# A change to a kernel

A Trainium2 kernel in Tile. Each change is traced through the code before it is run; then its result is given, and at the end why.

## The inputs

From the reference program:

~~~python
D_MODEL = 1024
BATCH = 1
SEQ = 1024
DEPTH = 1
HEAD_DIM = 64
A_Q_HEADS = 8
A_KV_HEADS = 2
A_WIDTH = A_Q_HEADS * HEAD_DIM
A_KV_WIDTH = A_KV_HEADS * HEAD_DIM
WINDOW = 128
BLOCK = 128
B_WIDTH = 256
B_BLOCKS = 4
B_BLOCK_DIM = B_WIDTH // B_BLOCKS
CONV_WIDTH = 4
LRU_C = 8.0
C_HEADS = 4
C_WIDTH = C_HEADS * HEAD_DIM
DECAY_RANK = 32
AICL_RANK = 32
VRES_RANK = 16
C_SHIFT_WIDTH = 3 * C_WIDTH + DECAY_RANK + AICL_RANK
GN_EPS = 64e-5
D_MIX = A_WIDTH + B_WIDTH + C_WIDTH
SPLIT_SIZES = (A_WIDTH, A_KV_WIDTH, A_KV_WIDTH, A_WIDTH,
               B_WIDTH, B_WIDTH,
               C_SHIFT_WIDTH, C_WIDTH)
D_IN = sum(SPLIT_SIZES)
LN_EPS = 1e-5
ALPHA = (2 * DEPTH) ** 0.25
BETA = (8 * DEPTH) ** -0.25
_first_inputs = first_inputs
_narrow_inputs = first_inputs
DEPTH_2 = 2
N_A = DEPTH_2 // 2
N_B = DEPTH_2 - N_A
N_META = 16
POOL_WINDOWS = (2, 4, 8, 16)
N_POOL_GROUPS = len(POOL_WINDOWS)
POOL_GROUP_DIM = D_MODEL // N_POOL_GROUPS
N_HEADS = 8
QK_NOPE_DIM = 128
def setup_inputs(seed=0):
    out = dict(first_inputs(seed))
    for name, value in second_inputs(seed + 1).items():
        if name != "x":
            out[name + "_2"] = value
    return out
def setup_inputs(seed=0):
    import zlib
    import numpy as np
    out = dict(_drawn_inputs(seed))
    spreads = {}
    factors = {'attn_sinks': 3.326,
     'meta_tokens_2': 3.48,
     'a_norm_2': 3.158,
     'a_scale_2': 3.119,
     'b_norm_2': 8.0,
     'b_q_norm_2': 8.0,
     'kv_norm_2': 8.0,
     'kv_lat_norm_2': 8.0,
     'router_g_bias_2': 22.047,
     'router_e_bias_2': 6.861}
    for name, (base, spread) in spreads.items():
        noise = np.random.default_rng([zlib.crc32(name.encode()), seed]).standard_normal(out[name].shape)
        drawn = base * np.exp(spread * noise) if base else spread * noise
        out[name] = __import__('jax').numpy.asarray(drawn.astype(out[name].dtype))
    for name, factor in factors.items():
        out[name] = (out[name] * factor).astype(out[name].dtype)
    return out
~~~

## The kernel

This version passes the check below. Parts that the changes do not touch are left out, as marked.

~~~python
import itertools
import numpy as np
from contextlib import ExitStack
import concourse.bacc as bacc
import concourse.bass as bass
import concourse.tile as tile
from concourse import mybir
from concourse._compat import with_exitstack
from concourse.bass_utils import run_bass_kernel_spmd
F32 = mybir.dt.float32
F32R = mybir.dt.float32r
BF16 = mybir.dt.bfloat16
I32 = mybir.dt.int32
AF = mybir.ActivationFunctionType
ALU = mybir.AluOpType
AX = mybir.AxisListType
PSUM = bass.MemoryType.PSUM
DRAM = bass.MemoryType.DRAM
D = 1024
S = 1024
NMETA = 16
L = S + NMETA
NT = 9
NE = 32
FE = 256
BIG = 1048576.0
EPS = 1e-6
def rows_of(i):
    return NMETA if i == 0 else 128
def tok0(i):
    return 0 if i == 0 else NMETA + 128 * (i - 1)
# ... lines 32 to 38 stand in the diff
    c = {}
    c["ident"] = np.eye(128, dtype=f)
    c["upper"] = (p[:, None] < p[None, :]).astype(f)
    tok = np.zeros((128, 2, NT), f)
    for i in range(NT):
        tok[:, 0, i] = tok0(i) + p + 1
        tok[:, 1, i] = tok0(i) + p + 1 - NMETA
    c["tok1"] = tok.reshape(128, 2 * NT)
    valid = np.ones((128, 2, NT), f)
    valid[NMETA:, 0, 0] = 0
    valid[:, 1, 0] = 0
    c["valid"] = valid.reshape(128, 2 * NT)
    c["iota"] = np.broadcast_to(p.astype(f), (128, 128)).copy()
    return {"ident": c["ident"], "base": np.concatenate([c[n] for n, _ in BASE_CONST], 1)}
def packed(a):
    cols = lambda x: x.reshape(-1, 128).T
    v = {}
# ... lines 56 to 62 stand in the diff
    v["sink"] = np.broadcast_to(a["attn_sinks"][0], (128, 8))
    o = {"vec": np.ascontiguousarray(np.concatenate([v[n] for n, _ in VECTORS], 1))}
    gw = np.zeros((128, 2, 2, 128), np.float32)
    for g, n in enumerate(("lru_wa", "lru_wx")):
        for b in range(4):
            r = slice((b % 2) * 64, (b % 2) * 64 + 64)
            gw[r, g, b // 2, r] = a[n][0, b]
    o["gw"] = gw
    w2 = np.stack([a["rwkv_w2"][0], a["rwkv_a2"][0]], 1)
    o["w2"] = np.ascontiguousarray(np.concatenate([w2] * 3, 0))
    return o
def moe_rows(lay):
    return (L, 0) if lay == 0 else (S, NMETA)
class Ctx:
    pass
def setup(K, ctx, cst):
    nc, tc = K.nc, K.tc
    K.const = ctx.enter_context(tc.tile_pool(name="const", bufs=1))
    K.small = K.moec = K.work = K.wring = None
    K.dram = ctx.enter_context(tc.tile_pool(name="dram", bufs=1, space=DRAM))
    K.ident = K.const.tile([128, 128], F32, name="ident")
    nc.scalar.dma_start(K.ident, cst["ident"])
    vec = K.const.tile([128, sum(n for _, n in VECTORS)], F32, name="vec")
    nc.scalar.dma_start(vec, K.A["vec"])
    K.vec = {}
    o = 0
    for name, n in VECTORS:
        K.vec[name] = vec[:, o:o + n]
        o += n
    K.vec["conv_w"] = K.vec["conv_w"].rearrange("p (q w) -> p q w", q=2)
# ... lines 93 to 98 left out
    K.upper_b = K.const.tile([128, 128], BF16, name="upper_b")
    nc.vector.tensor_copy(K.upper_b, K.upper)
    K.ones_b = K.const.tile([128, 128], BF16, name="ones_b")
    nc.vector.memset(K.ones_b, 1.0)
    K.mhalf = K.const.tile([128, 1], F32, name="mhalf")
    nc.vector.memset(K.mhalf, -0.5)
    K.rank8 = K.const.tile([128, 8], F32, name="rank8")
    nc.vector.tensor_scalar(K.rank8, K.iota[:, 0:8], -1.0, 8.0, op0=ALU.mult, op1=ALU.add)
    K.rank4 = K.rank8[:, 4:8]
    K.hn_d = [K.dram.tile([moe_rows(l)[0], D], F32, name=f"hn_d{l}") for l in range(2)]
    K.y_d = [K.dram.tile([2 * moe_rows(l)[0], D], F32, name=f"y_d{l}") for l in range(2)]
CH = 32
NCH = S // CH
HC = 0.5 * float(np.exp(-0.5))
# ... lines 113 to 115 left out
def first_constants():
# ... lines 117 to 120 left out
    sm = np.ones((128, 256), f)
    sm[:, ::CH] = 0
    c["scanm"] = sm
# ... lines 124 to 142 left out
def split(nc, src, hi, lo, scale=None):
    if scale is None:
        nc.scalar.activation(hi, src, AF.Copy)
    else:
        nc.scalar.activation(hi, src, AF.Copy, scale=scale)
    if scale is None:
        nc.vector.tensor_tensor(lo, src, hi.bitcast(F32), op=ALU.subtract)
    else:
        nc.vector.scalar_tensor_tensor(lo, src, scale, hi.bitcast(F32), op0=ALU.mult, op1=ALU.subtract)
class First:
    def __init__(f, K, cst):
        f.K = K
        nc, tc, A = K.nc, K.tc, K.A
        f.nc, f.tc, f.A = nc, tc, A
# ... lines 157 to 165 left out
        v = f.v = K.vec
# ... lines 167 to 172 left out
        nc.scalar.activation(sp[:, 0, :], sp[:, 0, :], AF.Exp, scale=-1.0)
# ... lines 174 to 185 left out
    def load_x(f):
        nc, K = f.nc, f.K
        f.xT = (f.arena[:, 0:8192].rearrange("p (j t) -> p j t", j=8).bitcast(F32R),
                f.arena[:, 8192:16384].rearrange("p (j t) -> p j t", j=8).bitcast(F32R))
        for i in range(8):
            x = f.io.tile([128, D], F32, name="x_in", tag="x_in", bufs=2)
            nc.sync.dma_start(x, f.A["x"][0, i * 128:(i + 1) * 128, :])
            for a in range(2):
                tp = f.ps.tile([128, 4, 128], F32, name="tpx", tag=("tpp", "yt")[a])
# ... lines 195 to 198 left out
    def mtile(f, cols, sink, eng=None):
        nc, K = f.nc, f.K
        m = sum(n for _, n in cols)
        raw = f.wp.tile([128, 8, 128], F32, name="wraw", tag="wraw", bufs=1)
# ... lines 203 to 218 left out
        nc, K, v = f.nc, f.K, f.v
# ... lines 220 to 226 left out
            nc.vector.scalar_tensor_tensor(xs[:m], d[:m], v["mu"][:m, mucol:mucol + 1], cs[:m, 1:S + 1], op0=ALU.mult,
                                           op1=ALU.add)
# ... lines 229 to 243 left out
    def low_rank(f, B, x3):
        nc, v = f.nc, f.v
        w3 = B.tile([96, 2, 256], F32R, name="w3", bufs=1)
        raw = B.tile([96, 2, 256], F32, name="w2", bufs=1)
# ... lines 248 to 263 left out
    def prep(f, P, u):
        nc, K, v = f.nc, f.K, f.v
        ts = slice(u * 256, (u + 1) * 256)
        W = [128, 2, 256]
        T = lambda n, b=1: P.tile(W, F32, name="p_" + n, tag="p_" + n, bufs=b)
# ... lines 269 to 278 left out
        tt, stt, gt = nc.vector.tensor_tensor, nc.vector.scalar_tensor_tensor, nc.gpsimd.tensor_tensor
# ... lines 280 to 287 left out
        tt(kk, kk, sq, op=ALU.mult)
        t = P.tile(W, F32, name="p_t", tag="p_w", bufs=3)
        stt(t, a, -1.0, bc("rwkv_ka"), op0=ALU.add, op1=ALU.mult)
        stt(k, t, 1.0, k, op0=ALU.add, op1=ALU.mult)
        tt(a, kk, a, op=ALU.mult)
        gt(t, r, bc("rwkv_rk"), op=ALU.mult)
        gt(t, t, k, op=ALU.mult)
# ... lines 295 to 297 left out
        stt(fl(bon), ps, 0.5, fl(vv), op0=ALU.mult, op1=ALU.mult)
# ... lines 299 to 303 left out
        gt(sg, Ls, sg, op=ALU.subtract)
        nc.scalar.activation(e, sg, AF.Exp, scale=-HC)
# ... lines 306 to 308 left out
        nc.scalar.activation(e2, Ls, AF.Exp, scale=-HC)
        nc.gpsimd.tensor_copy(f.pc[:, :, u * 8:(u + 1) * 8], e2[:, :, CH - 1::CH])
        gt(r, r, e2, op=ALU.mult)
        nc.scalar.dma_start(dr(f.d_op, 3, 4)[:, 0], r)
        e3 = P.tile(W, F32, name="p_e3", tag="p_w", bufs=3)
        nc.scalar.activation(e3, Ls, AF.Exp, scale=HC)
        tt(a, a, e3, op=ALU.mult)
        nc.scalar.dma_start(dr(f.d_op, 0, 1)[:, 0], a)
        gt(k, k, e3, op=ALU.mult)
# ... lines 318 to 355 left out
    def chain_load(f, R, g):
# ... lines 357 to 359 left out
        sh = lambda i: f.d_op[i, :, ts].rearrange("(q p) t -> p q t", p=128)
# ... lines 361 to 383 left out
    def chain(f, R, g, c, L):
        nc, K, v = f.nc, f.K, f.v
        bk, ar, vb, zb = f.bk[g % 2]
        ars, bon, yall = L
        if True:
            st = f.ps.tile([128, 512], F32, name="rs", tag="rs")
# ... lines 390 to 401 left out
            X = R.tile([128, 2, 64], F32, name="X", tag="X", bufs=2)
# ... lines 403 to 438 left out
    def chain_out(f, R, g, L):
        nc, K, v = f.nc, f.K, f.v
        ars, bon, yall = L
        ts = slice(g * 128, (g + 1) * 128)
        W = [128, 4, 64]
# ... lines 444 to 446 left out
        nc.vector.tensor_tensor(yall, yall, mean.to_broadcast(W), op=ALU.subtract)
# ... lines 448 to 453 left out
        nc.vector.tensor_tensor(yall, yall, var.to_broadcast(W), op=ALU.mult)
# ... lines 455 to 466 left out
    def gate(f, cols, m, eng=None):
        nc = f.nc
        def sink(h, ps):
# ... lines 470 to 473 left out
    def lru(f, P):
        nc, K, v = f.nc, f.K, f.v
        stt = nc.vector.scalar_tensor_tensor
        gw = P.tile([128, 2, 2, 128], F32, name="gw", bufs=1)
        nc.scalar.dma_start(gw, f.A["gw"])
        for q in range(2):
# ... lines 480 to 484 left out
            for h in range(2):
                t0 = h * 512
                T = lambda n, b=1: P.tile([128, 512], F32, name="u_" + n, tag="u_" + n, bufs=b)
# ... lines 488 to 513 left out
    def swa_kv(f, P):
        nc, K = f.nc, f.K
# ... lines 516 to 518 left out
        def vsink(h, ps):
            t = f.wp.tile([128, 512], F32, name="vch", tag="st", bufs=1)
            nc.scalar.activation(t, ps, AF.Copy)
            tp = f.ps.tile([128, 4, 128], F32, name="tpv", tag="tpp")
# ... lines 523 to 531 left out
    def swa_block(f, P, m, n, qT):
        nc, K, v = f.nc, f.K, f.v
# ... lines 534 to 537 left out
        sm = P.tile([128, 5, 2], F32, name="sm", tag="sm", bufs=3)
        for g in range(2):
# ... lines 540 to 544 left out
            nc.vector.tensor_tensor_reduce(s[:, g, k0:], sc[:, g, k0:], f.cst["maskw"][:, k0:], 1.0, v["sink"][:, hd:hd + 1],
                                           ALU.add, ALU.max, sm[:, 0, g:g + 1])
        sk = v["sink"][:, m::4]
        nc.vector.tensor_tensor(sm[:, 1, :], sk, sm[:, 0, :], op=ALU.subtract)
        nc.vector.tensor_scalar(sm[:, 0, :], sm[:, 0, :], -1.0, None, op0=ALU.mult)
        nc.scalar.activation(sm[:, 1, :], sm[:, 1, :], AF.Exp)
        for g in range(2):
            nc.scalar.activation(s[:, g, k0:], s[:, g, k0:], AF.Exp, bias=sm[:, 0, g:g + 1], accum_out=sm[:, 2, g:g + 1])
        nc.vector.tensor_tensor(sm[:, 2, :], sm[:, 2, :], sm[:, 1, :], op=ALU.add)
        nc.vector.reciprocal(sm[:, 3, :], sm[:, 2, :])
        tp = f.ps.tile([128, 2, 2, 128], F32, name="tpp", tag="tpp")
        b0 = k0 // 128
        for g in range(2):
            for b in range(b0, 2):
                nc.tensor.transpose(tp[:, g, b, :], s[:, g, b * 128:(b + 1) * 128], K.ident)
        pT = P.tile([128, 2, 2, 128], F32, name="pT", tag="pT", bufs=2)
        nc.scalar.activation(pT[:, :, b0:], tp[:, :, b0:], AF.Copy)
# ... lines 562 to 568 left out
        nc.vector.tensor_tensor(ob, o, sm[:, 3, :, None].to_broadcast([128, 2, 64]), op=ALU.mult)
        nc.tensor.transpose(f.oo[:, 1, n % 2], ob.rearrange("p g d -> p (g d)"), K.ident)
# ... lines 571 to 573 left out
    def out_weights(f):
# ... lines 575 to 577 left out
        for j in range(8):
            raw = f.wp.tile([128, D], F32, name="woraw", tag="wraw", bufs=1)
            if j < 4:
                nc.sync.dma_start(raw[0:64], wo[j * 64:j * 64 + 64, :])
                nc.sync.dma_start(raw[64:128], wo[256 + j * 64:256 + j * 64 + 64, :])
            else:
                nc.sync.dma_start(raw, wo[j * 128:(j + 1) * 128, :])
            split(nc, raw, f.whi[:, j, :], f.wlo[:, j, :])
    def out_proj(f, P, h):
        nc, K, A = f.nc, f.K, f.A
        whi, wlo = f.whi, f.wlo
        g = P.tile([128, 2, D], F32, name="lng", bufs=1)
        nc.scalar.dma_start(g[:, 0, :], A["ln_g"][0][None, :].to_broadcast([128, D]))
        nc.scalar.dma_start(g[:, 1, :], A["ln_b"][0][None, :].to_broadcast([128, D]))
        for i in range(8):
# ... lines 593 to 597 left out
            for c in range(2):
                cs = slice(c * 512, c * 512 + 512)
                ps = f.ps.tile([128, 512], F32, name="po", tag="acc", bufs=2)
# ... lines 601 to 610 left out
            nc.vector.tensor_scalar(x, x, mv[:, 0:1], mv[:, 3:4], op0=ALU.subtract, op1=ALU.mult)
            nc.gpsimd.tensor_tensor(x, x, g[:, 0, :], op=ALU.mult)
            nc.gpsimd.tensor_tensor(x, x, g[:, 1, :], op=ALU.add)
    def run(f, ctx):
        nc, tc, K = f.nc, f.tc, f.K
        with ExitStack() as st:
# ... lines 617 to 622 left out
            f.pc = yp.tile([128, 2, NCH], F32, name="pc", bufs=1)
            gates = [([(C_GB + q * 128, 128)], 4 + q) for q in range(2)] + [([(C_GC + q * 128, 128)], 6 + q) for q in range(2)]
            gates += [([(C_GA + m * 64, 64), (C_GA + 256 + m * 64, 64)], m) for m in range(4)]
            with pool("bk", "right") as R0:
                f.chain_init(R0)
                with pool("Dp") as Dp:
                    with pool("B") as B:
                        f.io = B
                        f.load_x()
                        f.c_cols(B)
# ... lines 633 to 637 left out
                    for cols, m in gates[:2]:
                        f.gate(cols, m, nc.gpsimd)
                    f.lru(Dp)
                for cols, m in gates[2:4]:
                    f.gate(cols, m, nc.gpsimd)
                with pool("Ep", "right") as P, pool("Fp") as R:
                    prev = None
                    for g in range(8):
                        L = f.chain_load(R, g)
                        for c in range(4):
                            f.chain(R, g, c, L)
                            if prev and c == 1:
                                f.chain_out(R, g - 1, prev)
                        prev = L
                    f.chain_out(R, 7, prev)
                    f.swa_kv(P)
                    for m in range(4):
                        f.gate(*gates[4 + m])
# ... lines 656 to 660 left out
            h = [hp.tile([128, D], F32, name=f"h{i}") for i in range(NT)]
            with pool("Op") as P:
                f.out_proj(P, h)
        return h
def first_max(K, v, n, rank, out, tag):
    nc = K.nc
    m = K.small.tile([128, NT, 1], F32, name="fm", tag=tag + "m", bufs=1)
    nc.vector.tensor_reduce(m, v, AX.X, ALU.max)
    eq = K.small.tile([128, NT, n], F32, name="fe", tag=tag + "e", bufs=1)
    nc.vector.tensor_tensor(eq, v, m.to_broadcast([128, NT, n]), op=ALU.is_equal)
    nc.vector.tensor_tensor(eq, eq, rank[:, None, :].to_broadcast([128, NT, n]), op=ALU.mult)
    k = K.small.tile([128, NT, 1], F32, name="fk", tag=tag + "k", bufs=1)
    nc.vector.tensor_reduce(k, eq, AX.X, ALU.max)
    nc.vector.tensor_tensor(out, eq, k.to_broadcast([128, NT, n]), op=ALU.is_equal)
    return m
# ... lines 676 to 683 stand in the diff
    g = P.tile([128, D], F32, name="fg", bufs=1)
    nc.scalar.dma_start(g, A["ffn_norm_2"][lay][None, :].to_broadcast([128, D]))
    lg = K.moec.tile([128, NT, 36], F32, name="lg", bufs=1)
    nc.vector.memset(lg[:, 0, :], 0.0)
    return wr, rb, g, lg
def moe_front(K, lay, P, i, x, C):
    nc = K.nc
# ... lines 691 to 781 stand in the diff
    nc.vector.tensor_scalar(z, ps[:, 0:64], 0.0, BIG, op0=ALU.is_equal, op1=ALU.mult)
    tab = P.tile([128, 2, 32], I32, name="tab", bufs=1)
    nc.vector.scalar_tensor_tensor(tab.rearrange("p a e -> p (a e)"), ps[:, 0:64], -1.0, z, op0=ALU.add, op1=ALU.add)
# ... lines 785 to 791 stand in the diff
        pats = ("(p j) f -> p j f", "(j p) d -> p j d")
    else:
        ws = [A[n][lay][bass.ds(e, 1)] for n in ("w_gate_2", "w_up_2", "w_down_2")]
        pats = ("o (p j) f -> p (o j) f", "o (j p) d -> p (o j) d")
    for q in range(2):
        nc.sync.dma_start(gu[:, q], ws[q].rearrange(pats[0], j=8))
    nc.sync.dma_start(wd, ws[2].rearrange(pats[1], j=2))
    return gu, wd
def halves(K, src):
    r = []
    for n in ("whi", "wlo"):
        t = K.work.tile([128, 1024], F32R, name=n, tag=n, bufs=4)
        r.append(t.rearrange("p (a b c) -> p a b c", a=src.shape[1], b=src.shape[2]))
    split(K.nc, src, r[0], r[1])
    return r
def expert(K, lay, w, src, dst, xg, y_d):
    nc = K.nc
    gu, wd = w
    nc.gpsimd.indirect_dma_start(out=xg, out_offset=None, in_=K.hn_d[lay],
                                 in_offset=bass.IndirectOffsetOnAxis(ap=src, axis=0),
                                 bounds_check=moe_rows(lay)[0] - 1, oob_is_err=False)
    xT = [K.work.tile([128, 8, 128], F32R, name=n, tag=n, bufs=2) for n in ("xThi", "xTlo")]
    for a in range(2):
        tp = K.ps_t.tile([128, 4, 128], F32, name="tp", tag="tp")
        for j in range(4):
            nc.tensor.transpose(tp[:, j, :], xg[:, (4 * a + j) * 128:(4 * a + j + 1) * 128], K.ident)
        split(nc, tp, xT[0][:, 4 * a:4 * a + 4, :], xT[1][:, 4 * a:4 * a + 4, :])
    pg = K.ps_m.tile([128, 2, FE], F32, name="pg", tag="pg")
    for b in range(4):
        hi, lo = halves(K, gu[:, :, 2 * b:2 * b + 2, :])
        for i in range(2):
            j = 2 * b + i
            mm3(nc, pg, (xT[0][:, j, :], xT[1][:, j, :]), (hi[:, :, i, :], lo[:, :, i, :]), start=j == 0, stop=j == 7)
    sg = K.work.tile([128, FE], F32, name="sg", tag="sg", bufs=2)
    nc.scalar.activation(sg, pg[:, 0, :], AF.Silu)
    hh = K.work.tile([128, FE], F32, name="hh", tag="hh", bufs=2)
    nc.vector.tensor_tensor(hh, sg, pg[:, 1, :], op=ALU.mult)
    th = K.ps_a.tile([128, 4, 128], F32, name="th", tag="acc")
    for j in range(2):
        nc.tensor.transpose(th[:, j, :], hh[:, j * 128:(j + 1) * 128], K.ident)
    hT = [K.work.tile([128, 2, 128], F32R, name=n, tag=n, bufs=2) for n in ("hhhi", "hhlo")]
    split(nc, th[:, 0:2, :], hT[0], hT[1])
    y = K.work.tile([128, D], F32, name="ye", tag="ye", bufs=2)
    py = K.ps_m.tile([128, 2, 512], F32, name="py", tag="py", bufs=1)
    for j in range(2):
        hi, lo = halves(K, wd[:, j:j + 1, :].rearrange("p o (q d) -> p o q d", q=2))
        for q in range(2):
            mm3(nc, py[:, q], (hT[0][:, j, :], hT[1][:, j, :]), (hi[:, 0, q, :], lo[:, 0, q, :]), start=j == 0, stop=j == 1)
    nc.scalar.activation(y, py.rearrange("p q d -> p (q d)"), AF.Copy)
    st = nc.gpsimd.indirect_dma_start(out=y_d, out_offset=bass.IndirectOffsetOnAxis(ap=dst, axis=0),
                                      in_=y, in_offset=None, bounds_check=2 * moe_rows(lay)[0] - 1, oob_is_err=False)
# ... lines 843 to 867 stand in the diff
    y_d = K.y_d[lay]
    n = moe_rows(lay)
    yv = y_d.rearrange("(j t) d -> t j d", j=2)
    for i in range(lay, NT):
        r = rows_of(i)
        y = P.tile([128, 2, D], F32, name="yc", tag="yc", bufs=K.ybufs)
        t0 = tok0(i) - n[1]
        nc.sync.dma_start(y[:r], yv[t0:t0 + r])
        for j in range(2):
            nc.vector.scalar_tensor_tensor(h[i][:r], y[:r, j], gate[:r, i, j:j + 1], h[i][:r], op0=ALU.mult, op1=ALU.add)
        yield i
def moe_more(K, lay, R, y_d):
    nc, tc = K.nc, K.tc
    n = nc.values_load(R["cnt"][0:1, 0:1], min_val=0, max_val=L)
    with tc.If(n > 128):
        nblk = (n + 127) // 128
        with K.pool("mov") as K.small:
            pos = K.small.tile([128, 2, NT], F32, name="pos2", bufs=1)
            nc.vector.tensor_copy(pos, R["pos"])
            with tc.For_i(1, nblk, 1) as b:
                nc.vector.tensor_scalar(pos, pos, -128.0, None, op0=ALU.add)
                tab = slot_table(K, R, pos, K.small)
                with tc.For_i(0, NE, 1) as e:
                    K.scat = []
                    w = load_expert(K, lay, e)
                    sd = K.small.tile([128, 2], I32, name="sd", bufs=1)
                    nc.vector.tensor_copy(sd[:, 0:1], tab[:, 0, bass.ds(e, 1)])
                    nc.vector.tensor_copy(sd[:, 1:2], tab[:, 1, bass.ds(e, 1)])
                    expert(K, lay, w, sd[:, 0:1], sd[:, 1:2], K.xg[0], y_d)
WIN = (2, 4, 8, 16)
ASCALE = float((128 + 64) ** -0.5)
def second_constants():
# ... lines 900 to 919 left out
    pos = np.arange(L).astype(f)
    inv = (np.float64(10000.0) ** (-(np.arange(0, 64, 2) / 64.0))).astype(f)
    ang = pos[:, None] * inv[None, :]
# ... lines 923 to 932 left out
    rq[0:64] = cs[NMETA:, q].T
    rq[64:96], rq[96:128] = -sn[NMETA:].T, sn[NMETA:].T
# ... lines 935 to 944 left out
    return ss[:rows, 2:3]
def bcast_row(K, P, src, name, n=D):
    t = P.tile([128, n], F32, name=name, bufs=1)
    K.nc.scalar.dma_start(t, src[None, :].to_broadcast([128, n]))
    return t
def load_const(K, P, cst, names):
    o = {}
    for n in names:
        t = P.tile(list(cst[n].shape), F32, name="c" + n, bufs=1)
        K.nc.scalar.dma_start(t, cst[n])
        o[n] = t
    return o
def pool_mixer(K, P, cst, h, then):
    nc, A = K.nc, K.A
    C = load_const(K, P, cst, ("band", "halo", "band0"))
# ... lines 960 to 966 stand in the diff
    nc.vector.tensor_tensor(raw, raw, s4, op=ALU.mult)
    w = [P.tile([128, 4, 2, 256], F32R, name=n, bufs=1) for n in ("awhi", "awlo")]
    split(nc, raw, w[0], w[1])
    hn = []
    for i in range(NT):
        r = rows_of(i)
        rs = rstd(K, P, h[i][:r], r, D, "a")
        t = P.tile([128, D], F32, name="hna", tag="hna", bufs=3)
        nc.vector.scalar_tensor_tensor(t[:r], h[i][:r], rs, g[:r], op0=ALU.mult, op1=ALU.mult)
        hn.append(t)
        pp = [P.tile([128, 8, 128], F32R, name=n, tag=n, bufs=2) for n in ("pphi", "pplo")]
        for a in range(2):
            ps = K.ps_t.tile([128, 4, 128], F32, name="pb", tag="tp")
            for b in range(4):
# ... lines 981 to 983 left out
                band = C["band0"][:, q, 0:16] if i == 0 else C["band"][:, q, :]
                nc.tensor.matmul(ps[:, b, :r], lhsT=t[:r, cs], rhs=band, start=True, stop=i == 0)
                if i == 1:
                    nc.tensor.matmul(ps[:, b, :16], lhsT=hn[0][:16, cs], rhs=C["band0"][:, q, 16:32], start=False, stop=True)
                elif i > 1:
                    nc.tensor.matmul(ps[:, b, :16], lhsT=hn[i - 1][:, cs], rhs=C["halo"][:, q, :], start=False, stop=True)
            split(nc, ps[:, :, :r], pp[0][:, 4 * a:4 * a + 4, :r], pp[1][:, 4 * a:4 * a + 4, :r])
        for a in range(2):
            ps = K.ps_a.tile([128, 512], F32, name="pa", tag="acc")
            for b in range(2):
                q = 2 * a + b
                for j in range(2):
                    mm3(nc, ps[:r, b * 256:(b + 1) * 256], (pp[0][:, 2 * q + j, :r], pp[1][:, 2 * q + j, :r]),
# ... lines 997 to 1000 left out
class Mla:
    def __init__(m, K, cst):
        m.K, m.cst = K, cst
        m.nc, m.A = K.nc, K.A
        m.oT_d = K.dram.tile([8, 128, S], F32, name="oT_d")
        m.h_d = K.dram.tile([S, D], F32, name="h_d")
        v = m.v = K.vec
# ... lines 1008 to 1013 left out
    def gained(m, P, src, k, n, gain, name, bufs=1):
        nc = m.nc
        raw = P.tile([128, k, n], F32, name=name + "r", tag=name + "r", bufs=bufs)
        nc.sync.dma_start(raw, src)
        w = [P.tile([128, k, n], F32R, name=name + x, tag=name + x, bufs=bufs) for x in ("hi", "lo")]
        for j in range(k):
            split(nc, raw[:, j], w[0][:, j], w[1][:, j], scale=gain[:, j:j + 1])
        return w
    def rope_op(m, P, ps, r, i, nh, out, tag):
        nc = m.nc
        c = m.rope[:r, i, 0][:, None, :].to_broadcast([r, nh, 64])
# ... lines 1025 to 1027 left out
        for a in range(2):
            s = m.rope[:r, i, 1, 32 * a:32 * a + 32][:, None, :].to_broadcast([r, nh, 32])
            nc.vector.tensor_tensor(w[:r, :, 32 * a:32 * a + 32], ps[:, :, 32 - 32 * a:64 - 32 * a], s, op=ALU.mult)
        sh = [r, nh, 2, 64]
        nc.vector.tensor_tensor(out, u[:r][:, :, None, :].to_broadcast(sh), w[:r][:, :, None, :].to_broadcast(sh), op=ALU.add)
    def front_weights(m, P):
        nc, K, A, v = m.nc, m.K, m.A, m.v
        m.wf = []
        for src, c, gain in ((A["w_dkv_2"], 320, v["kv_norm_2"]), (A["b_w_dq_2"][0], 384, v["b_norm_2"])):
            hi, lo = (P.tile([128, 8, c], F32R, name=f"wf{n}{c}", bufs=1) for n in ("hi", "lo"))
            for j in range(8):
                raw = P.tile([128, 384], F32, name="wfr", tag="wfr", bufs=4)
                nc.gpsimd.dma_start(raw[:, :c], src[j * 128:(j + 1) * 128, :])
                split(nc, raw[:, :c], hi[:, j], lo[:, j], scale=gain[:, j:j + 1])
            m.wf.append((hi, lo))
    def front(m, P, h, tiles):
        nc, K, A, v = m.nc, m.K, m.A, m.v
        m.rope = load_const(K, P, m.cst, ("rope",))["rope"]
        wkv, wq = m.wf
        for i in tiles:
# ... lines 1048 to 1050 left out
            rs = rstd(K, P, x[:r], r, D, "f")
# ... lines 1052 to 1054 left out
            nc.vector.tensor_scalar(hs[:r], x[:r], rs, None, op0=ALU.mult)
            hT = [P.tile([128, 8, 128], F32R, name=n, tag=n, bufs=2) for n in ("hThi", "hTlo")]
            for a in range(2):
                tp = K.ps_t.tile([128, 4, 128], F32, name="tph", tag="tp")
                for j in range(4):
                    nc.tensor.transpose(tp[:, j, :r], hs[:r, (4 * a + j) * 128:(4 * a + j + 1) * 128], K.ident[:r, :r])
                split(nc, tp[:, :, :r], hT[0][:, 4 * a:4 * a + 4, :r], hT[1][:, 4 * a:4 * a + 4, :r])
            c = K.ps_a.tile([128, 512], F32, name="pc", tag="acc")
            for j in range(8):
                mm3(nc, c[:r, :320], (hT[0][:, j, :r], hT[1][:, j, :r]), (wkv[0][:, j, :], wkv[1][:, j, :]),
# ... lines 1065 to 1070 left out
            tp = K.ps_f.tile([128, 4, 128], F32, name="tpc", tag="t")
            for j in range(2):
                nc.tensor.transpose(tp[:, j, :r], cn[:r, j * 128:(j + 1) * 128], K.ident[:r, :r])
            nc.tensor.transpose(tp[:, 2, :r], kr[:r].rearrange("p a b d -> p (a b d)"), K.ident[:r, :r])
            ts = slice(t0, t0 + r)
            split(nc, tp[:, 0:2, :r], m.ckT[0][:, :, ts], m.ckT[1][:, :, ts])
            nc.scalar.activation(m.kr1[:, ts], tp[:, 2, :r], AF.Copy)
            nc.vector.tensor_tensor(m.krl[:, ts], tp[0:64, 2, :r], m.kr1[0:64, ts].bitcast(F32), op=ALU.subtract)
            if i == 0:
                continue
            cq = K.ps_f.tile([128, 512], F32, name="pq", tag="q")
            for j in range(8):
                mm3(nc, cq[:, :384], (hT[0][:, j, :], hT[1][:, j, :]), (wq[0][:, j, :], wq[1][:, j, :]),
# ... lines 1084 to 1087 left out
            tp = K.ps_f.tile([128, 4, 128], F32, name="tpq", tag="t")
            for j in range(3):
                nc.tensor.transpose(tp[:, j, :], qn[:, j * 128:(j + 1) * 128], K.ident)
            ts = slice((i - 1) * 128, i * 128)
            split(nc, tp[:, 0:3, :], m.cqT[0][:, :, ts], m.cqT[1][:, :, ts])
    def k_proj(m, P, hd):
        nc, K = m.nc, m.K
        w = m.gained(P, m.A["w_uk_2"].rearrange("(j p) h d -> p j h d", p=128)[:, :, hd, :], 2, 128, m.v["kv_lat_norm_2"], "uk")
# ... lines 1096 to 1103 left out
    def q_weights(m, P, hd):
        nc, A = m.nc, m.A
        src = A["b_w_uq_2"][0].rearrange("(j p) h d -> p j h d", p=128)[:, :, hd, :]
        raw = P.tile([128, 3, 192], F32, name="uq", tag="uq", bufs=1)
# ... lines 1108 to 1116 left out
        nc, K = m.nc, m.K
# ... lines 1118 to 1127 left out
        nc, K = m.nc, m.K
# ... lines 1129 to 1143 left out
    def v_proj(m, P, pr, tiles, part=None):
        nc, K = m.nc, m.K
# ... lines 1146 to 1161 left out
        nc, K, A, v = m.nc, m.K, m.A, m.v
# ... lines 1163 to 1198 left out
    def values(m, P, hd, p, vt, pT):
        nc, K = m.nc, m.K
        po = K.ps_a.tile([128, 512], F32, name="po", tag="acc")
        last = 2 * p + 2
        order = [0, last] + list(range(1, last))
# ... lines 1204 to 1210 left out
        nc.scalar.activation(o, po[:, :256], AF.Copy)
        nc.sync.dma_start(m.oT_d[hd, :, p * 256:(p + 1) * 256], o)
    def softmax(m, P, i, qn, qr, kn, mk, idb, pT, q0):
        nc, K = m.nc, m.K
# ... lines 1215 to 1224 left out
        if i == 8:
            sx = K.ps_a.tile([128, 512], F32, name="sx", tag="acc")
            parts.append(sx[:, :ch[2]])
# ... lines 1228 to 1240 left out
        nc.vector.tensor_reduce(s[:, 0:1], sc[:, 0:two, :ch[0]], AX.XY, ALU.max, negate=True)
        if i == 8:
            nc.vector.tensor_reduce(s[:, 1:2], parts[2], AX.X, ALU.max, negate=True)
            nc.vector.tensor_tensor(s[:, 0:1], s[:, 0:1], s[:, 1:2], op=ALU.min)
        n2 = two * ch[0]
        nc.scalar.activation(pw[:, 0:n2].rearrange("p (c w) -> p c w", c=two), sc[:, 0:two, :ch[0]], AF.Exp, bias=s[:, 0:1],
                             accum_out=s[:, 2:3])
        if i == 8:
            nc.scalar.activation(pw[:, n2:n], parts[2], AF.Exp, bias=s[:, 0:1], accum_out=s[:, 3:4])
            nc.vector.tensor_tensor(s[:, 2:3], s[:, 2:3], s[:, 3:4], op=ALU.add)
        nc.vector.reciprocal(s[:, 4:5], s[:, 2:3])
        nc.vector.tensor_scalar(pw[:, :n], pw[:, :n], s[:, 4:5], None, op0=ALU.mult)
        for j0 in range(0, i + 1, 4):
            j1 = min(j0 + 4, i + 1)
            tp = K.ps_t.tile([128, 4, 128], F32, name="tpP", tag="tp")
            for j in range(j0, j1):
                nc.tensor.transpose(tp[:, j - j0, :], pw[:, tok0(j):tok0(j) + 128], K.ident)
            split(nc, tp[:, :j1 - j0, :], pT[0][:, j0:j1, q0:q0 + 128], pT[1][:, j0:j1, q0:q0 + 128])
    def out_proj(m, P, h, then):
        nc, K, A = m.nc, m.K, m.A
        w = []
        for j in range(8):
            raw = P.tile([128, D], F32, name="woraw", tag="woraw", bufs=2)
            nc.gpsimd.dma_start(raw, A["b_w_o_2"][0][j * 128:(j + 1) * 128, :])
            w.append([P.tile([128, D], F32R, name=f"wo{n}{j}", bufs=1) for n in ("hi", "lo")])
            split(nc, raw, w[j][0], w[j][1])
        for i in range(8):
# ... lines 1268 to 1274 left out
            for c in range(2):
                cs = slice(c * 512, c * 512 + 512)
                ps = K.ps_a.tile([128, 512], F32, name="po2", tag="acc")
# ... lines 1278 to 1281 left out
def final_norm(K, P, h, out, tiles):
    nc = K.nc
    g = bcast_row(K, P, K.A["final_norm_2"], "fin")
    for i in tiles:
        rs = rstd(K, P, h[i], 128, D, "n")
        o = P.tile([128, D], F32, name="fo", tag="fo", bufs=3)
        nc.vector.scalar_tensor_tensor(o, h[i], rs, g, op0=ALU.mult, op1=ALU.mult)
        nc.sync.dma_start(out[0, (i - 1) * 128:i * 128, :], o)
def second(K, m, cst, h_pool_open, h, out):
    tc, nc = K.tc, K.nc
    pool = K.pool = lambda n, side="left": tc.tile_pool(name=n, bufs=1, side=side, reuse_waits="tile")
    psum = lambda n, b: tc.tile_pool(name=n, bufs=b, space=PSUM, reuse_waits="tile")
    nc.sync.dma_start(h[0][:16], K.A["meta_tokens_2"])
    K.ring = 3
    K.ps_a = K.pctx.enter_context(tc.tile_pool(name="ps_a", bufs=2, space=PSUM, reuse_waits="tile"))
    K.ps_t = K.pctx.enter_context(tc.tile_pool(name="ps_t", bufs=2, space=PSUM, reuse_waits="tile"))
    octx = ExitStack()
    K.ybufs = 2
# ... lines 1300 to 1308 stand in the diff
            m.outputs(O)
            with pool("mf") as P, psum("ps_g", 2) as K.ps_f:
                m.front(P, h, moe_add(K, 0, P, h, gate))
    h_pool_open.close()
    with pool("ma") as P, psum("ps_q", 2) as K.ps_s:
        m.attention(P)
    octx.close()
    with pool("hp2", "right") as H, pool("mc1", "right") as K.moec:
        h = [None] + [H.tile([128, D], F32, name=f"hh{i}", bufs=1) for i in range(1, NT)]
        with pool("mfr", "right") as F, psum("ps_f", 3) as K.ps_f:
            C = moe_consts(K, 1, F)
# ... lines 1320 to 1326 stand in the diff
@with_exitstack
def tile_model(ctx, tc, A, cst, out):
    K = Ctx()
    K.nc, K.tc, K.A = tc.nc, tc, A
    setup(K, ctx, cst)
    m = Mla(K, cst)
    hctx = ExitStack()
    K.pctx = ctx
    with tc.tile_pool(name="c1", bufs=1) as K.c1:
        f = First(K, cst)
        h = f.run(hctx)
    second(K, m, cst, hctx, h, out)
_INS = ["x", "w_in", "w_out", "ln_g", "ln_b", "meta_tokens_2", "a_norm_2", "a_w_2", "a_scale_2", "b_w_dq_2", "b_w_uq_2",
        "b_w_o_2", "w_dkv_2", "w_uk_2", "w_uv_2", "ffn_norm_2", "router_g_2", "router_g_bias_2", "router_e_2",
        "router_e_bias_2", "w_gate_2", "w_up_2", "w_down_2", "final_norm_2"]
def kernel(**inputs):
    nc = bacc.Bacc("TRN2", target_bir_lowering=False, num_devices=1)
    arrays, A, C = {}, {}, {}
    given = {n: np.ascontiguousarray(inputs[n]) for n in _INS}
    given.update(packed({n: np.asarray(a) for n, a in inputs.items()}))
    for name, a in given.items():
        arrays[f"in_{name}"] = a
        A[name] = nc.dram_tensor(f"in_{name}", a.shape, mybir.dt.from_np(a.dtype), kind="ExternalInput").ap()
    cst = dict(constants())
    cst.update(first_constants())
    cst.update(second_constants())
    for name, a in cst.items():
        arrays[f"c_{name}"] = a
        C[name] = nc.dram_tensor(f"c_{name}", a.shape, F32, kind="ExternalInput").ap()
    out = nc.dram_tensor("out", (1, S, D), F32, kind="ExternalOutput").ap()
    with tile.TileContext(nc) as tc:
        tile_model(tc, A, C, out)
    r = run_bass_kernel_spmd(nc, [arrays], core_ids=[0])
    return r.results[0]["out"]
~~~

## The check

Each version is built for the chip and then run in the instruction-level simulator with its race detector on. The run must end, and the outputs must be finite and agree with the reference within bounds. A version can fail by a data race, a semaphore race, a deadlock, NaN or inf, wrong values, a read of memory that it has not written, or a refusal by the build. The simulator fills memory that was never written with NaN and refuses most reads of bytes that still belong to an earlier tile. Tile gives a tile its slot at its first write; tiles of one tag take their slots in the order in which the code first writes them, while other ready work may be reordered; a deadlock over slots is found when the kernel is built. The race detector takes semaphore waits and drains, with what follows from them, as order. Queue order serves between TensorE's matmuls and transposes, except in the row-tile case below; on another engine it does not order a compute instruction's write after an earlier compute instruction's read, whatever the distance. It also counts as data races, when nothing orders them, two engines on one PSUM bank and 32-partition quadrant, reads included; two matmuls from different row tiles of one tiling mode into one bank and quadrant; and two Pool instructions in which different Q7 cores both read or both write the same 16 partitions, the cores being counted from each operand's start partition. A wait on an engine's compute instruction covers its earlier compute instructions. Most reads of SBUF or PSUM bytes last written under another tensor's name are refused, padding included.

## Change 1, to the kernel above

~~~diff
--- before.py
+++ after.py
@@ -32,7 +32,7 @@
 BASE_CONST = (("upper", 128), ("tok1", 2 * NT), ("valid", 2 * NT), ("iota", 128))
 VECTORS = (("rwkv_w0", 2), ("rwkv_a0", 2), ("rwkv_kk", 2), ("rwkv_ka", 2), ("rwkv_gn_w", 2), ("rwkv_gn_b", 2), ("conv_b", 2),
            ("lru_ba", 2), ("lru_bx", 2), ("lru_lambda", 2), ("rwkv_rk", 2), ("b_norm_2", 8), ("b_q_norm_2", 3), ("kv_norm_2", 8),
-           ("kv_lat_norm_2", 2), ("conv_w", 8), ("mu", 7), ("sink", 8))
+           ("kv_lat_norm_2", 2), ("ffn_norm_2", 16), ("conv_w", 8), ("mu", 7), ("sink", 8))
 def constants():
     f = np.float32
     p = np.arange(128)
@@ -56,7 +56,7 @@
     for n in ("rwkv_w0", "rwkv_a0", "rwkv_kk", "rwkv_ka", "rwkv_gn_w", "rwkv_gn_b", "conv_b", "lru_ba", "lru_bx", "lru_lambda",
               "rwkv_rk", "b_norm_2", "b_q_norm_2"):
         v[n] = cols(a[n][0])
-    for n in ("kv_norm_2", "kv_lat_norm_2"):
+    for n in ("kv_norm_2", "kv_lat_norm_2", "ffn_norm_2"):
         v[n] = cols(a[n])
     v["conv_w"] = a["conv_w"][0].reshape(4, 2, 128).transpose(2, 1, 0).reshape(128, 8)
     v["mu"] = cols(np.concatenate([a["rwkv_mu"][0], np.zeros(64, np.float32)]))
@@ -676,8 +676,9 @@
 def moe_consts(K, lay, P):
     nc, A = K.nc, K.A
     wr = P.tile([128, 8, 36], F32, name="wr", bufs=1)
-    nc.scalar.dma_start(wr[:, :, 0:4], A["router_g_2"][lay].rearrange("(p j) e -> p j e", j=8))
-    nc.scalar.dma_start(wr[:, :, 4:36], A["router_e_2"][lay].rearrange("(p j) e -> p j e", j=8))
+    nc.scalar.dma_start(wr[:, :, 0:4], A["router_g_2"][lay].rearrange("(j p) e -> p j e", p=128))
+    nc.scalar.dma_start(wr[:, :, 4:36], A["router_e_2"][lay].rearrange("(j p) e -> p j e", p=128))
+    nc.vector.tensor_tensor(wr, wr, K.vec["ffn_norm_2"][:, 8 * lay:8 * lay + 8, None].to_broadcast([128, 8, 36]), op=ALU.mult)
     rb = P.tile([128, 36], F32, name="rb", bufs=1)
     nc.scalar.dma_start(rb[:, 0:4], A["router_g_bias_2"][lay][None, :].to_broadcast([128, 4]))
     nc.scalar.dma_start(rb[:, 4:36], A["router_e_bias_2"][lay][None, :].to_broadcast([128, 32]))
@@ -691,91 +692,92 @@
     wr, rb, g, lg = C
     r = rows_of(i)
     t0 = tok0(i) - moe_rows(lay)[1]
+    hT = P.tile([128, 8, 128], F32, name="hT", tag="hT", bufs=2)
+    for a in range(2):
+        tp = K.ps_f.tile([128, 4, 128], F32, name="tp", tag="f")
+        for j in range(4):
+            nc.tensor.transpose(tp[:, j, :r], x[:r, (4 * a + j) * 128:(4 * a + j + 1) * 128], K.ident[:r, :r])
+        nc.scalar.activation(hT[:, 4 * a:4 * a + 4, :r], tp[:, :, :r], AF.Copy)
     rs = rstd(K, P, x[:r], r, D, "m")
+    pl = K.ps_f.tile([128, 512], F32, name="pl", tag="f")
+    for j in range(8):
+        nc.tensor.matmul(pl[:r, 0:36], lhsT=hT[:, j, :r], rhs=wr[:, j, :], start=j == 0, stop=j == 7)
+    nc.vector.scalar_tensor_tensor(lg[:r, i, :], pl[:r, 0:36], rs, rb[:r], op0=ALU.mult, op1=ALU.add)
     hn = P.tile([128, D], F32, name="hn", tag="hn", bufs=2)
     nc.vector.scalar_tensor_tensor(
         hn[:r].rearrange("t (j p) -> t p j", j=8), x[:r].rearrange("t (p j) -> t p j", j=8), rs,
         g[:r].rearrange("t (p j) -> t p j", j=8), op0=ALU.mult, op1=ALU.mult)
     nc.sync.dma_start(K.hn_d[lay][t0:t0 + r, :], hn[:r])
-    hT = P.tile([128, 8, 128], F32, name="hT", tag="hT", bufs=2)
-    for a in range(2):
-        tp = K.ps_f.tile([128, 4, 128], F32, name="tp", tag="f")
-        for j in range(4):
-            nc.tensor.transpose(tp[:, j, :r], hn[:r, (4 * a + j) * 128:(4 * a + j + 1) * 128], K.ident[:r, :r])
-        nc.scalar.activation(hT[:, 4 * a:4 * a + 4, :r], tp[:, :, :r], AF.Copy)
-    pl = K.ps_f.tile([128, 512], F32, name="pl", tag="f")
-    for j in range(8):
-        nc.tensor.matmul(pl[:r, 0:36], lhsT=hT[:, j, :r], rhs=wr[:, j, :], start=j == 0, stop=j == 7)
-    nc.vector.tensor_tensor(lg[:r, i, :], pl[:r, 0:36], rb[:r], op=ALU.add)
 def moe_route(K, lay, lg):
     nc = K.nc
     sm, mc = K.small, K.moec
-    B = lambda ap, sh: ap.to_broadcast(sh)
-    goh = sm.tile([128, NT, 4], F32, name="goh", bufs=1)
+    T = lambda n, sh, p=sm, dt=F32: p.tile([128] + sh, dt, name=n, bufs=1)
+    tt, stt, gt = nc.vector.tensor_tensor, nc.vector.scalar_tensor_tensor, nc.gpsimd.tensor_tensor
+    goh = T("goh", [NT, 4])
     gm = first_max(K, lg[:, :, 0:4], 4, K.rank4, goh, "g")
-    e4 = sm.tile([128, NT, 4], F32, name="e4", bufs=1)
-    nc.vector.tensor_tensor(e4, lg[:, :, 0:4], B(gm, [128, NT, 4]), op=ALU.subtract)
-    nc.scalar.activation(e4, e4, AF.Exp)
-    s4 = sm.tile([128, NT, 1], F32, name="s4", bufs=1)
-    nc.vector.tensor_reduce(s4, e4, AX.X, ALU.add)
-    pr = sm.tile([128, NT, 8, 4], F32, name="pr", bufs=1)
-    nc.vector.tensor_tensor(pr, lg[:, :, 4:36].rearrange("p t (g e) -> p t e g", g=4),
-                            goh[:, :, None, :].to_broadcast([128, NT, 8, 4]), op=ALU.mult)
-    sel = sm.tile([128, NT, 8], F32, name="sel", bufs=1)
+    pr, sel = T("pr", [NT, 8, 4]), T("sel", [NT, 8])
+    tt(pr, lg[:, :, 4:36].rearrange("p t (g e) -> p t e g", g=4), goh[:, :, None, :].to_broadcast([128, NT, 8, 4]), op=ALU.mult)
     nc.vector.tensor_reduce(sel[:, :, :, None], pr, AX.X, ALU.add)
-    oh = sm.tile([128, 2, NT, 8], F32, name="oh", bufs=1)
+    gt(goh, goh, K.valid[:, lay * NT:(lay + 1) * NT, None].to_broadcast([128, NT, 4]), op=ALU.mult)
+    oh = T("oh", [2, NT, 8])
     m1 = first_max(K, sel, 8, K.rank8, oh[:, 0], "a")
-    sel2 = sm.tile([128, NT, 8], F32, name="sel2", bufs=1)
-    nc.vector.scalar_tensor_tensor(sel2, oh[:, 0], -3e38, sel, op0=ALU.mult, op1=ALU.add)
+    sel2 = T("sel2", [NT, 8])
+    stt(sel2, oh[:, 0], -3e38, sel, op0=ALU.mult, op1=ALU.add)
     m2 = first_max(K, sel2, 8, K.rank8, oh[:, 1], "b")
-    gate = mc.tile([128, NT, 2], F32, name="gate")
-    d = sm.tile([128, NT, 1], F32, name="gd", bufs=1)
-    nc.vector.tensor_tensor(d, m2, m1, op=ALU.subtract)
-    nc.scalar.activation(d, d, AF.Exp)
-    den = sm.tile([128, NT, 1], F32, name="gden", bufs=1)
-    nc.vector.scalar_tensor_tensor(den, d, 1.0, s4, op0=ALU.add, op1=ALU.mult)
-    nc.vector.reciprocal(gate[:, :, 0:1], den)
-    nc.vector.tensor_tensor(gate[:, :, 1:2], gate[:, :, 0:1], d, op=ALU.mult)
-    nc.vector.tensor_tensor(goh, goh, K.valid[:, lay * NT:(lay + 1) * NT, None].to_broadcast([128, NT, 4]), op=ALU.mult)
-    eo = K.tabs.tile([128, 2, NT, 32], F32, name="eo", bufs=1)
-    for j in range(2):
-        nc.vector.tensor_tensor(
-            eo[:, j].rearrange("p t (g e) -> p t g e", g=4), goh[:, :, :, None].to_broadcast([128, NT, 4, 8]),
-            oh[:, j][:, :, None, :].to_broadcast([128, NT, 4, 8]), op=ALU.mult)
-    both = sm.tile([128, NT, 32], BF16, name="both", bufs=1)
-    nc.vector.tensor_tensor(both, eo[:, 0], eo[:, 1], op=ALU.add)
-    pre = sm.tile([128, NT + 1, 32], BF16, name="pre", bufs=1)
-    nc.vector.memset(pre[:, 0, :], 0.0)
-    for i in range(NT):
-        nc.vector.tensor_tensor(pre[:, i + 1, :], pre[:, i, :], both[:, i, :], op=ALU.add)
+    gb = goh[:, :, :, None].to_broadcast([128, NT, 4, 8])
+    top2 = T("top2", [NT, 8])
+    tt(top2, oh[:, 0], oh[:, 1], op=ALU.add)
+    both = T("both", [NT, 32], dt=BF16)
+    tt(both.rearrange("p t (g e) -> p t g e", g=4), gb, top2[:, :, None, :].to_broadcast([128, NT, 4, 8]), op=ALU.mult)
     pp = K.ps_a.tile([128, 512], F32, name="pp", tag="acc")
     nc.tensor.matmul(pp[:, 0:NT * 32], lhsT=K.upper_b, rhs=both.rearrange("p t e -> p (t e)"), start=True, stop=False)
-    nc.tensor.matmul(pp[:, 0:NT * 32], lhsT=K.ones_b, rhs=pre[:, 0:NT, :].rearrange("p t e -> p (t e)"),
-                     start=False, stop=True)
-    pos = K.tabs.tile([128, 2, NT], F32, name="pos", bufs=1)
+    for k in range(1, NT):
+        nc.tensor.matmul(pp[:, k * 32:NT * 32], lhsT=K.ones_b, rhs=both[:, 0:NT - k, :].rearrange("p t e -> p (t e)"),
+                         start=False, stop=k == NT - 1)
+    pc = K.ps_a.tile([128, 512], F32, name="pc", tag="acc")
+    for k in range(NT):
+        nc.tensor.matmul(pc[:, 0:32], lhsT=K.ones_b, rhs=both[:, k, :], start=k == 0, stop=k == NT - 1)
+    eo = T("eo", [2, NT, 32], K.tabs)
     for j in range(2):
-        t = sm.tile([128, NT, 32], F32, name="pt", bufs=1)
-        nc.vector.tensor_tensor(t, pp[:, 0:NT * 32].rearrange("p (t e) -> p t e", e=32), eo[:, j], op=ALU.mult)
+        (tt if j == 0 else gt)(eo[:, j].rearrange("p t (g e) -> p t g e", g=4), gb,
+                               oh[:, j][:, :, None, :].to_broadcast([128, NT, 4, 8]), op=ALU.mult)
+    rhs = T("srhs", [2, NT, 2, 32], K.tabs)
+    for j in range(2):
+        row = K.tok1[:, lay * NT:(lay + 1) * NT]
+        for a in range(2):
+            if a and j:
+                off = T("off", [NT])
+                nc.gpsimd.tensor_scalar(off, row, float(moe_rows(lay)[0]), None, op0=ALU.add)
+                row = off
+            gt(rhs[:, j, :, a, :], eo[:, j], row[:, :, None].to_broadcast([128, NT, 32]), op=ALU.mult)
+    pos = T("pos", [2, NT], K.tabs)
+    for j in range(2):
+        t = T("pt", [NT, 32])
+        tt(t, pp[:, 0:NT * 32].rearrange("p (t e) -> p t e", e=32), eo[:, j], op=ALU.mult)
         nc.vector.tensor_reduce(pos[:, j, :, None], t, AX.X, ALU.add)
-    pc = K.ps_a.tile([128, 512], F32, name="pc", tag="acc")
-    nc.tensor.matmul(pc[:, 0:32], lhsT=K.ones_b, rhs=pre[:, NT, :], start=True, stop=True)
-    cnt = K.tabs.tile([128, 1], F32, name="cnt", bufs=1)
+    cnt, cnti = T("cnt", [1], K.tabs), T("cnti", [1], K.tabs, I32)
+    R = dict(pos=pos, rhs=rhs, cnt=cnti)
+    R["tab"] = slot_table(K, R, pos, K.tabs)
     nc.vector.tensor_reduce(cnt, pc[:, 0:32], AX.X, ALU.max)
-    cnti = K.tabs.tile([128, 1], I32, name="cnti", bufs=1)
     nc.vector.tensor_copy(cnti, cnt)
-    rhs = K.tabs.tile([128, 2, NT, 2, 32], F32, name="srhs", bufs=1)
-    for j in range(2):
-        nc.vector.tensor_tensor(rhs[:, j, :, 0, :], eo[:, j], K.tok1[:, lay * NT:(lay + 1) * NT, None].to_broadcast([128, NT, 32]), op=ALU.mult)
-        nc.vector.scalar_tensor_tensor(rhs[:, j, :, 1, :], eo[:, j], float(j * moe_rows(lay)[0]), rhs[:, j, :, 0, :], op0=ALU.mult,
-                                       op1=ALU.add)
-    return dict(gate=gate, pos=pos, rhs=rhs, cnt=cnti)
+    e4, s4, d, den = T("e4", [NT, 4]), T("s4", [NT, 1]), T("gd", [NT, 1]), T("gden", [NT, 1])
+    gate = R["gate"] = mc.tile([128, NT, 2], F32, name="gate")
+    tt(e4, lg[:, :, 0:4], gm.to_broadcast([128, NT, 4]), op=ALU.subtract)
+    nc.scalar.activation(e4, e4, AF.Exp)
+    nc.vector.tensor_reduce(s4, e4, AX.X, ALU.add)
+    tt(d, m2, m1, op=ALU.subtract)
+    nc.scalar.activation(d, d, AF.Exp)
+    stt(den, d, 1.0, s4, op0=ALU.add, op1=ALU.mult)
+    nc.vector.reciprocal(gate[:, :, 0:1], den)
+    tt(gate[:, :, 1:2], gate[:, :, 0:1], d, op=ALU.mult)
+    return R
 def slot_table(K, R, pos, P):
     nc = K.nc
     ps = K.ps_a.tile([128, 512], F32, name="pst", tag="acc")
-    for i in range(NT):
-        for j in range(2):
-            oh = K.small.tile([128, 128], F32, name="poh", tag="poh", bufs=4)
-            nc.vector.tensor_scalar(oh, K.iota, pos[:, j, i:i + 1], None, op0=ALU.is_equal)
+    for j in range(2):
+        for i in range(NT):
+            oh = K.small.tile([128, 128], F32, name="poh", tag="poh", bufs=6)
+            (nc.gpsimd if i % 3 == 2 else nc.vector).tensor_scalar(oh, K.iota, pos[:, j, i:i + 1], None, op0=ALU.is_equal)
             nc.tensor.matmul(ps[:, 0:64], lhsT=oh, rhs=R["rhs"][:, j, i].rearrange("p a e -> p (a e)"),
                              start=(i == 0 and j == 0), stop=(i == NT - 1 and j == 1))
     z = K.small.tile([128, 64], F32, name="tz", tag="tz", bufs=1)
@@ -785,7 +787,7 @@
     return tab
 def load_expert(K, lay, e):
     nc, A = K.nc, K.A
-    gu = K.wring.tile([128, 2, 8, FE], F32, name="wgu", tag="gu", bufs=2)
+    gu = K.wring.tile([128, 2, 8, FE], F32, name="wgu", tag="gu", bufs=3)
     wd = K.wring.tile([128, 2, D], F32, name="wd", tag="wd", bufs=3)
     if isinstance(e, int):
         ws = [A[n][lay, e] for n in ("w_gate_2", "w_up_2", "w_down_2")]
@@ -843,25 +845,30 @@
     for o in K.scat:
         K.tc.declare_no_dep(st.ins, o.ins, reason="other rows")
     K.scat.append(st)
-def moe_experts(K, lay, lg):
+AHEAD = 2
+def moe_experts(K, lay, lg, ahead):
     nc, tc = K.nc, K.tc
     pool = K.pool
     y_d = K.y_d[lay]
     with pool("mtab") as K.tabs:
         with pool("mrt") as K.small:
             R = moe_route(K, lay, lg)
-            tab = slot_table(K, R, R["pos"], K.tabs)
+            tab = R["tab"]
         with pool("mexp") as K.work, tc.tile_pool(name="ps_m", bufs=2, space=PSUM, reuse_waits="tile") as K.ps_m:
             K.xg = []
             for b in range(2):
                 t = K.work.tile([128, D], F32, name=f"xg{b}", bufs=1)
                 nc.gpsimd.memset(t, 0.0)
                 K.xg.append(t)
-            moe_more(K, lay, R, y_d)
             K.scat = []
+            w = list(ahead)
             for e in range(NE):
-                w = load_expert(K, lay, e)
-                expert(K, lay, w, tab[:, 0, e:e + 1], tab[:, 1, e:e + 1], K.xg[e % 2], y_d)
+                if e == NE - len(ahead):
+                    moe_more(K, lay, R, y_d)
+                    K.scat = []
+                expert(K, lay, w[e], tab[:, 0, e:e + 1], tab[:, 1, e:e + 1], K.xg[e % 2], y_d)
+                if len(w) < NE:
+                    w.append(load_expert(K, lay, len(w)))
     return R["gate"]
 def moe_add(K, lay, P, h, gate):
     nc = K.nc
@@ -960,7 +967,7 @@
     g = bcast_row(K, P, A["a_norm_2"][0], "an")
     sc = P.tile([128, D], F32, name="asc", tag="hna", bufs=3)
     nc.scalar.dma_start(sc, A["a_scale_2"][0][None, :].to_broadcast([128, D]))
-    raw = K.wring.tile([128, 2, D], F32, name="awraw", tag="wd", bufs=3)
+    raw = P.tile([128, 2, D], F32, name="awraw", bufs=1)
     raw = raw.rearrange("p a (b d) -> p (a b) d", d=256).rearrange("p (g j) d -> p g j d", g=4)
     nc.sync.dma_start(raw, A["a_w_2"][0].rearrange("g (j p) d -> p g j d", p=128))
     s4 = sc.rearrange("p (g d) -> p g d", g=4)[:, :, None, :].to_broadcast([128, 4, 2, 256])
@@ -1300,9 +1307,10 @@
     with pool("mc0", "right") as K.moec:
         with pool("wr0", "right") as K.wring:
             with pool("pm") as P, psum("ps_f", 3) as K.ps_f:
+                ahead = [load_expert(K, 0, e) for e in range(AHEAD)]
                 C = moe_consts(K, 0, P)
                 pool_mixer(K, P, cst, h, lambda i: moe_front(K, 0, P, i, h[i], C))
-            gate = moe_experts(K, 0, C[3])
+            gate = moe_experts(K, 0, C[3], ahead)
         with pool("fw", "right") as P:
             m.front_weights(P)
             O = octx.enter_context(pool("mo"))
@@ -1320,7 +1328,7 @@
             with pool("mw") as P:
                 m.out_proj(P, h, lambda i: moe_front(K, 1, F, i, h[i], C))
         with pool("wr1", "right") as K.wring:
-            gate = moe_experts(K, 1, C[3])
+            gate = moe_experts(K, 1, C[3], [load_expert(K, 1, e) for e in range(AHEAD)])
         K.ybufs = 4
         with pool("fn") as P:
             final_norm(K, P, h, out, moe_add(K, 1, P, h, gate))
~~~

### Trace

1. Hunks in diff order.
 - `VECTORS` and `packed`: a 16-column `ffn_norm_2` enters `vec`.
 - `moe_consts`: `wr` is loaded as `(j p)` and scaled by the gain.
 - `moe_front`: transposes raw `x`; `rs` is applied after the matmul; tag `hT` and PSUM tag `f` move earlier.
 - `moe_route`: rewritten; prefix sums go to TensorE, several operations to Pool, `slot_table` is called inside, and the gate comes last. PSUM tag `acc`.
 - `slot_table`: j outer, i inner; `poh` bufs 4 to 6; every third on Pool.
 - `load_expert`: `gu` bufs 2 to 3.
 - `moe_experts`: two experts ahead; `moe_more` before expert 30.
 - `pool_mixer`: `awraw` moves from `wring` tag `wd` to `P`.
 - `second`: passes `ahead`.

2. Does the new vector land where it is read? `cols(a[n])` reshapes (2, 1024) to 16 rows of 128 and transposes, giving 128×16; column 8·lay+j, partition p is gain[lay, 128j+p]. Both the width in `VECTORS` and the concatenation follow the list, so `conv_w`, `mu` and `sink` shift together. `vec` is loaded whole in `setup`, before any read.

3. Do weights and activations agree on the index? `wr[p, j]` is now feature 128j+p. The transpose of `x[:r, (4 * a + j) * 128:...]` puts feature 128(4a+j)+p at `hT[p, 4a+j]`. These match. The product is Σ x·g·w, and `scalar_tensor_tensor(lg, pl, rs, rb, mult, add)` scales it by the row's `rs` and adds the bias: the old value, up to rounding. It has one PSUM input, plus SBUF `rb` and a [r,1] scalar, which is legal on VectorE. The permuted `hn` is still stored for the experts, whose `(p j)` weights are unchanged.

4. Edge tile i=0, r=16: `hT[:, :, :16]` is written and `[:, j, :16]` read; `lg` rows 16 to 127 keep the memset. In layer 1, tile 0 is never written by `moe_front` and stays zero. The three `f` tiles per call are still tp, tp, pl in three bufs. Near-ties in routing could flip from the new rounding, but only within fp32 rounding error.

5. Masking of `goh`: `pr` reads unmasked `goh`, then Pool multiplies it by `valid` in place. Could the write pass the VectorE read? Both touch the same tile, so Tile's dependency tracking adds the wait. `sel` thus stays unmasked as before, and `gb` is used only later in code, so it sees the mask.

6. Prefix sums. `both` = masked goh × (oh0+oh1), all 0 or 1. `pp` takes the upper matmul on 288 columns with start, then k=1 adds `both[0:8]` to columns 32:288, k=4 adds `both[0:5]` to 128:288, and k=8 adds `both[0:1]` to 256:288. Block t gets both[t-1] through both[0], each once: the old `pre[t]`. Only the first matmul has start, so the rest accumulate, as the Trainium skill says for matmuls without `first_mm`. The final `stop` covers only block 8; the skill says `last_mm` has no observable effect on hardware. `pool_mixer` also closes with `stop` on the first 16 columns only and then reads all of them. `pc` sums nine blocks: the old `pre[:, NT]`.

7. Can the `acc` slots deadlock? Two bufs, with first writes in the order pp, pc, pst. `pst` must wait for a slot. `pp` is last read by the two `pt` products, which read `pp` and `eo` alone; `pst`'s operands come from `pos` and `rhs`. `pp`'s release does not need `pst`, and the later `pc` read does not need it either. No cycle.

8. Row table. For a=0 the row is `tok1`; for j=1, a=1 it is `off` = tok1+N; for j=0, a=1 it is `tok1`. The old form was eo·jN + eo·tok, which is the same number. `off` is made once. Pool operands are all SBUF: `eo`, `oh`, `goh`, `valid`, `tok1`, `off`, `rhs`, `iota`, `pos` and the `poh` tiles. None is PSUM; the `pp` products stay on VectorE. All start at partition 0 over 128 partitions, so each Q7 core stays on its own 16. The skill warns about Pool reading what another core wrote; here the cores match, and Tile adds waits in any case.

9. `slot_table` order: the first pair is (j0,i0) with start, a middle one is (j0,i5) on Pool, the last is (j1,i8) with stop and also on Pool. Eighteen matmuls form one group. `poh` tiles circulate over six slots, each freed by its own matmul, so no cycle. Is `is_equal` with a [128,1] scalar legal on Pool? The skill does not list that form either way; this is a residual risk.

10. Names: the T tiles `gd`, `gden`, `e4`, `s4`, `top2`, `off`, `pt` do not clash with the `first_max` tags gm/ge/gk, am/ae/ak, bm/be/bk. The `am`, `bm` and `gm` tiles are written once each, so the late gate reads hold the right data. `cnti` is written before `moe_route` returns, and `moe_more` reads it later.

11. The weight ring. Before e=0, w0 and w1 hold two `gu` slots. After expert 0, w2 takes the third; after expert 1, w3 takes w0's. A middle trip, e=15: w17 takes w14's slot. After expert 29, w31 takes w28's slot. At e=30 the list has 32 entries, w30 and w31 hold two slots, and the loop's own `load_expert` needs one: w29's, freed by expert 29. `wd` also has three. Does the loop starve? With two `gu` bufs it would; the diff raises it to 3. `awraw` leaving tag `wd` also keeps that ring for the ahead pairs.

12. Scatters. `K.scat` is emptied in `moe_more` and again after it, so the loop's scatter keeps its dependency on scatters 0 to 29 and expert 30 keeps its own on the loop's; 31 is freed only from 30. The destinations are one row per (token, j), so they are disjoint. `xg[0]` now holds finite rows of earlier experts instead of zeros; rows skipped by the gather are skipped by the scatter too. How Tile joins the skipped `If` path with earlier waits is not printed; `moe_more` sat between tracked accesses before as well.

13. Space. `wring` is 3·16384+3·8192 = 73728 bytes. In the `pm` phase the visible tiles of `P` come to about 82000, `h` to 36864, lg/gate and constants to about 4500: near 197000 of about 212800. `rstd`'s scratch is left out, so the total cannot be closed; one or two 4096-byte tiles fit. In the expert phase, `work` is about 74000, the tables about 8000 and `mov` about 4000, near 200000 with `h` and the ring. Layer 1 has `hp2` at 32768 and `mfr` closed, which is no tighter.

14. Weighing. No step reached a failure. The riskiest new access is the loop's weight load while w30 and w31 are held, closed by `tag="gu", bufs=3`. Remaining doubts are unseen `rstd` space, Pool `is_equal` legality and weights held across the dynamic loop. The forecast is that the version passes.

Verdict before the run: it passes the check (chance of passing: 77 in 100).

### Result

The version passed the check.

## Why change 1 passed

A near version deadlocked:

~~~text
DeadlockException: Deadlock detected!
Tile wgu_9861 (needed by I-9751, BassTileConditionalBlock from kernel.py::889) is waiting for a slot of tag 'gu' of pool 'wr0' (bufs=2); all of that tag's slots are held by wgu_9630, wgu_9732.
If the tiles on a line above must be live at the same time, raise bufs= for their tag or give some of them another tag.
  line 1365, in kernel: with tile.TileContext(nc) as tc:
~~~

From that version to this one:

~~~diff
--- before.py
+++ after.py
@@ -788,5 +788,5 @@
 def load_expert(K, lay, e):
     nc, A = K.nc, K.A
-    gu = K.wring.tile([128, 2, 8, FE], F32, name="wgu", tag="gu", bufs=2)
+    gu = K.wring.tile([128, 2, 8, FE], F32, name="wgu", tag="gu", bufs=3)
     wd = K.wring.tile([128, 2, D], F32, name="wd", tag="wd", bufs=3)
     if isinstance(e, int):
~~~

The version could most easily have broken where `moe_more` now runs: at `e == NE - len(ahead)`, which is e=30. The list `w` then has 32 entries, and the pairs for experts 30 and 31 are loaded but not yet used, so each holds one `gu` slot. Inside its dynamic loop `moe_more` calls `load_expert` once per body, and that `wgu` needs a third slot. The line `tag="gu", bufs=3` supplies it: w29's slot is free once expert 29 has read it.

The near version differs only in `bufs=2`. Its message names a `wgu` needed by a `BassTileConditionalBlock`, with both slots held by two other `wgu` tiles. These are likely the pairs of experts 30 and 31, though the message gives only tile ids. They are released by `expert` calls that the code places after the block and whose first writes of the tags `whi` and `wlo` must follow the block's, and the conditional is scheduled as one unit, so the wait closes a cycle.

In the kernel before the change `moe_more` ran before any expert's weights were loaded, so two slots sufficed. `wd` already had three.

The rule comes from the message: all of a tag's slots were held by tiles live at the same time. The build found the cycle, so no program reached a chip.

The trace in hindsight. The forecast was right. Step 11 decided it: it counted w30, w31 and the loop's own load against three slots and said two would starve, which the near version's run confirms.

Recounted: 3·16384 + 3·8192 = 73728 bytes for the ring; the k=8 matmul covers columns 256 to 288; 18 matmuls in `slot_table`.

Step 13 rested on left-out lines (`rstd`'s scratch), step 9 on a guess about `is_equal` on Pool, and step 12 left open how the skipped `If` path joins earlier waits. The pass settles these doubts for the build and the simulator only; a chip was not run.

To carry over. When tiles are prefetched across a conditional block or dynamic loop that allocates from the same tag, count the prefetched tiles still held on entry plus the block's own, and check that `bufs` covers the sum.
